# A change to a kernel

A Trainium2 kernel in raw Bass. Each change is traced through the code before it is run; then its result is given, and at the end why.

## The inputs

From the reference program:

~~~python
D_MODEL = 2048
BATCH = 1
SEQ = 256
DEPTH = 1
CHUNK = 64
MIX_WIDTH = D_MODEL
CONV_CH = MIX_WIDTH // 2
SSM_CH = MIX_WIDTH - CONV_CH
CONV_WIDTH = 31
SSM_GROUP_WIDTH = 16
SSM_GROUPS = SSM_CH // SSM_GROUP_WIDTH
SSM_STATE = 64
IN_COLS = 2 * CONV_CH + 2 * SSM_CH
N_GROUPS = 4
EXPERTS_PER_GROUP = 8
TOP_K = 2
D_EXPERT = 512
EPS = 1e-6
kernel_name = 'hymba_conformer_s5_hmoe_trunk'
~~~

The reference program's inputs, by name, type and shape:

~~~text
x: float32 [1, 256, 2048]
c: float32 [1, 2048]
w_ada: float32 [1, 2048, 12288]
b_ada: float32 [1, 12288]
norm1_g: float32 [1, 2048]
w_in: float32 [1, 2048, 4096]
conv_w: float32 [1, 31, 1024]
conv_b: float32 [1, 1024]
conv_ln_g: float32 [1, 1024]
conv_ln_b: float32 [1, 1024]
ssm_a_re: float32 [1, 64, 64]
ssm_a_im: float32 [1, 64, 64]
ssm_b_re: float32 [1, 64, 64, 16]
ssm_b_im: float32 [1, 64, 64, 16]
ssm_c_re: float32 [1, 64, 16, 64]
ssm_c_im: float32 [1, 64, 16, 64]
ssm_d: float32 [1, 1024]
ssm_log_dt: float32 [1, 64]
out_norm_conv_g: float32 [1, 1024]
out_norm_ssm_g: float32 [1, 1024]
w_out: float32 [1, 2048, 2048]
norm2_g: float32 [1, 2048]
router_group_w: float32 [1, 2048, 4]
router_group_b: float32 [1, 4]
router_expert_w: float32 [1, 4, 2048, 8]
router_expert_b: float32 [1, 4, 8]
exp_w_gate: float32 [1, 4, 8, 2048, 512]
exp_w_up: float32 [1, 4, 8, 2048, 512]
exp_w_down: float32 [1, 4, 8, 512, 2048]
final_norm_g: float32 [2048]
~~~

## The kernel

This version passes the check below. Parts that the changes do not touch are left out, as marked.

~~~python
import math
from contextlib import ExitStack
import concourse.bass as bass
from concourse import mybir
ALU = mybir.AluOpType
ACT = mybir.ActivationFunctionType
AX = mybir.AxisListType
F32 = mybir.dt.float32
I32 = mybir.dt.int32
U32 = mybir.dt.uint32
P = 128
D = 2048
T = 256
TT = T // P
KD = D // P
CH = 1024
CT_ = CH // P
TAPS = 31
PAD = TAPS - 1
G, HG, S = 64, 16, 64
PAIRS = G // 2
QUADS = PAIRS // 4
HALF = T // 2
NG, NE, F = 4, 8, 512
EXP = NG * NE
SLOTS = 64
BE = 4
NB = EXP // BE
JOBS = (T // SLOTS) * NB
N = 512
EPS = 1e-6
MAGIC = 1.5 * 2.0 ** 23
TWO_PI_DOWN = 6.283185
PI_DOWN = 3.1415925
# ... lines 35 to 37 left out
RING = 12
UNIT = 2048
A_UNITS, B_UNITS, C_UNITS, D_UNITS = 32, 96, 16, 48
B_ORDER = [8, 9, 10, 11, 0, 1, 2, 3, 4, 5, 6, 7]
def ring_use(n):
    if n < A_UNITS:
        return n % 8, n // 8
    r, s = divmod(n - A_UNITS, RING)
    s = B_ORDER[s]
    return s, r + (4 if s < 8 else 0)
D_BASE = A_UNITS + B_UNITS + C_UNITS
D_USES = [13 if s < 8 else 10 for s in range(RING)]
CHUNKS = [(2048, "u"), (1024, "gate"), (0, "value"), (1536, "gate"), (512, "value"), (2560, "u"),
          (3072, "out_gate"), (3584, "out_gate")]
FIRST_TILE = [0, 0, 0, 4, 4, 4, 0, 4]
U_CHUNKS, VALUE_CHUNKS = (0, 5), (2, 4)
ADA_PARTS = [2, 3, 4, 5]
DRIVE_AT = [4, 5, 7, 8, 24, 26, 28, 30]
READ_AT = [7, 8, 10, 11, 28, 30, 32, 34]
SUM_AT = [25, 27, 29]
SIDE_STEPS = 35
def side_jobs(g):
    return [("drive", q) for q in range(QUADS) if DRIVE_AT[q] == g] + \
        [("read", q) for q in range(QUADS) if READ_AT[q] == g] + \
        [("sum", n) for n in range(3) if SUM_AT[n] == g]
def tile_stored(q):
    return 2 * U_CHUNKS[q // 4] + (q % 4) // 2 + 1
def trunk(nc, a, out):
    ctx = ExitStack()
    with ctx:
        def sb(name, shape, dt=F32):
            return ctx.enter_context(nc.sbuf_tensor(name, shape, dt))
        def sem(name):
            return ctx.enter_context(nc.semaphore(name))
        ring = sb("ring", [P, RING, UNIT])
        KB = 256
        arena = sb("arena", [P, 122 * KB])
        def at(kb, words, parts=P):
            o = int(kb * KB)
            return arena[0:parts, o:o + words]
        hT = at(0, 16 * KB).rearrange("p (k t) -> p k t", k=KD)
        cosT = at(16, 16 * KB).rearrange("p (q t) -> p q t", q=PAIRS)
# ... lines 80 to 103 left out
        x1T = at(0, 16 * KB).rearrange("p (k t) -> p k t", k=KD)
        x1 = at(66, 16 * KB).rearrange("p (t d) -> p t d", t=TT)
        gate1 = at(82, 8 * KB)
        gtmp = at(90, 4 * KB).rearrange("p (b n) -> p b n", b=2)
        xT = at(16, 16 * KB).rearrange("p (k t) -> p k t", k=KD)
        acc = at(32, 16 * KB).rearrange("p (t d) -> p t d", t=TT)
        yexp = at(48, 8 * KB).rearrange("p (n c) -> p n c", n=4)
# ... lines 111 to 113 left out
        onehot = at(0, 2 * KB).rearrange("p (x s) -> p x s", x=TT * BE)
        pick = at(62, 2 * KB).rearrange("p (t s) -> p t s", t=TT)
        wpick = at(64, 2 * KB).rearrange("p (t s) -> p t s", t=TT)
        junk = at(2, 2 * KB)
# ... lines 118 to 125 left out
        g2 = sb("g2", [P, KD])
        mod = sb("mod", [P, 6, KD])
        bada = sb("bada", [P, 4, KD])
        own = sb("own", [P, 32])
# ... lines 130 to 147 left out
        def small(shape, dt_=F32, parts=P):
            words = math.prod(shape)
            v = arena[0:parts, place[0]:place[0] + words]
            place[0] += words
            if dt_ != F32:
                v = v.bitcast(dt_)
            if len(shape) == 2:
                v = v.rearrange("p (a b) -> p a b", a=shape[0])
            if len(shape) == 3:
                v = v.rearrange("p (a b c) -> p a b c", a=shape[0], b=shape[1])
            return v
        before = small([P])
        ones = small([P])
# ... lines 161 to 190 left out
        ps = ctx.enter_context(nc.psum_tensor("ps", [P, 8, N], F32))
        ab_dram = nc.dram_tensor("scale_shift_scratch", [2, D], F32, kind="Internal").ap()
        gate_dram = nc.dram_tensor("gate_scratch", [2, D], F32, kind="Internal").ap()
# ... lines 194 to 298 left out
        wpicks_ready = sem("weighted_picks_ready")
        gathered = sem("tokens_gathered")
        tok_even = sem("tokens_even_stored")
        tok_odd = sem("tokens_odd_stored")
        picks_turned = sem("picks_turned")
        scatter_ready = sem("scatter_ready")
# ... lines 305 to 325 left out
        def col(v):
            return v.rearrange("(p k) -> p k", k=KD)
        def b_unit(n):
            it, s = divmod(n, RING)
            u, kind = divmod(s, 3)
            if kind == 0:
                return ("in", it, u)
            m = it * 8 + 2 * u + kind - 1
            return ("ada", m // KD, m % KD)
        C_ORDER = [(n, q) for n in range(3) for q in (0, 1)] + [(n, q) for n in range(3) for q in (2, 3)] \
            + [(3, q) for q in range(4)]
        OUT_BANKS = [(0, 1), (4, 5), (2, 3), (0, 1)]
        block = ctx.enter_context(nc.Block())
        @block.sync
        def _(sp):
# ... lines 341 to 344 left out
            def start(n, s, dst, src):
                if s in last_user:
                    sp.wait_ge(consumed, last_user[s] + 1)
                last_user[s] = n
                sp.dma_start(dst, src).then_inc(landed[s], 16)
# ... lines 350 to 364 left out
            for m in range(C_UNITS):
# ... lines 366 to 368 left out
                if m == 8:
                    sp.wait_ge(side_done, QUADS)
                    sp.dma_start(x1, a["x"][0].rearrange("(t p) d -> p t d", p=P)).then_inc(x_again, 16)
                start(n, s, ring[:, s, :].rearrange("p (k n) -> p k n", k=4),
                      w_out[:, 4 * q:4 * q + 4, c * N:(c + 1) * N])
            def job_units(j, e0):
                m = 0
                for pr in range(2):
                    for stage in range(3):
                        for u in range(4):
                            for x in range(2):
                                s = m % RING
                                e = e0 + (2 * pr + x)
                                sp.wait_ge(consumed, j * D_UNITS + (D_BASE + m - RING + 1))
                                if stage < 2:
                                    w = (w_gate, w_up)[stage]
                                    src = w[bass.ds(e, 1), :, u * UNIT:(u + 1) * UNIT].rearrange("e p n -> (e p) n")
                                    dst = ring[:, s, :]
# ... lines 387 to 406 left out
        def _(pe):
            mm = nc.tensor.matmul
            def tr(dst, src, k):
                return nc.tensor.transpose(dst, src, ident[0:k, 0:k])
            def ada_unit(n, bank, k):
                s, u = ring_use(n)
                pe.wait_ge(landed[s], 16 * (u + 1))
                for j in range(4):
                    last = mm(ps[32 * j:32 * j + 32, bank, :], ccol[:, k:k + 1].to_broadcast([P, 32]), ring[:, s, j * N:(j + 1) * N],
                              start=(k == 0), stop=(k == KD - 1), skip_group_check=True)
                return last
            def turn_x(b):
                for k in (2 * b, 2 * b + 1):
                    for t in range(TT):
                        pe.wait_ge(x_normed, t + 1)
                        if b >= 4:
                            pe.wait_ge(x_stored, b - 3)
                        o = (k % 2) * T + t * P
                        last = tr(ps[:, 4 + b % 4, o:o + P], xr[:, t, k:D:KD], P)
                last.then_inc(x_turned, 1)
# ... lines 427 to 466 left out
            def channel_sum(n):
                pe.wait_ge(sum_consts, 1)
                pe.wait_ge(reduced, n + 1)
                if n < 3:
                    pe.wait_ge(side_stored, sum(g < SUM_AT[n] for g in READ_AT))
                    if n:
                        pe.wait_ge(sum_kept, n)
                else:
                    pe.wait_ge(drive_read, QUADS)
                mm(ps[:, 3 if n < 3 else 7, 0:T], mean_w, csum, start=True, stop=True).then_inc(sums, 1)
            def side(g):
                for job, q in side_jobs(g):
                    if job == "drive":
# ... lines 480 to 483 left out
                        for c in range(2):
                            for r in range(4):
                                last = mm(ps[:, 4 + r, c * T:(c + 1) * T], driveT[:, c, q, :], apart[:, r, :],
                                          start=True, stop=True)
                        last.then_inc(drive_done, 1)
                    elif job == "read":
# ... lines 490 to 495 left out
                        b = q % 2
                        mm(ps[:, 3, 0:T], skip[:, :], uT[:, q, :], start=True, stop=False, skip_group_check=True)
                        for c, w, x in ((0, 0, 0), (0, 1, 1), (1, 0, 1), (1, 1, 0)):
                            for r in range(4):
                                last = mm(ps[32 * r:32 * r + 32, 3, 0:T], readT[:, c, q, 32 * r:32 * r + 32],
                                          rot[:, b, w, r, x * T:(x + 1) * T], start=False,
                                          stop=(c == 1 and w == 1), skip_group_check=True)
                        last.then_inc(side_done, 1)
                    else:
                        channel_sum(q)
            for it in range(8):
                for u in range(4):
                    for kind in range(3):
                        n = A_UNITS + it * RING + 3 * u + kind
                        s, use = ring_use(n)
                        if kind == 0:
                            pe.wait_ge(landed[s], 16 * (use + 1))
                            for kk in range(4):
                                k = 4 * u + kk
                                if it == 0:
                                    pe.wait_ge(h_ready, k + 1)
                                for j in range(4):
                                    if k == 0 and it > 0 and j % 2 == 0:
                                        pe.wait_ge(chunk_stored, 2 * it - 1 + j // 2)
                                    last = mm(ps[:, j // 2, (j % 2) * T:(j % 2 + 1) * T],
                                              ring[:, s, kk * N + j * P:kk * N + (j + 1) * P], hT[:, k, :],
                                              start=(k == 0 and j % 2 == 0), stop=(k == KD - 1), skip_group_check=True)
                            last.then_inc(consumed, 1)
                            if u == 3:
# ... lines 525 to 537 left out
            def out_units(ms):
                for m in ms:
# ... lines 540 to 550 left out
                    if m == 6:
                        pe.wait_ge(ys_ready, CT_)
                    for kk in range(4):
                        for t in range(TT):
                            if m == 12 and kk == 0:
                                pe.wait_ge(x1_ready, t + 1)
                            first = q == 0 and kk == 0
                            end = q == 3 and kk == 3
                            last = mm(ps[:, OUT_BANKS[c][t], :], src[:, k0 + kk, t * P:(t + 1) * P],
                                      ring[:, s, kk * N:(kk + 1) * N], start=first, stop=end, skip_group_check=True)
                    last.then_inc(consumed, 1)
                    if q == 3:
                        pe.drain().then_inc(out_done, 1)
            def turn_x1(n):
                for t in range(TT):
                    pe.wait_ge(x1_ready, 2 * n + t + 1)
                    for h in range(2):
# ... lines 568 to 571 left out
                        for i in range(2):
                            k = 4 * n + 2 * h + i
                            last = tr(ps[:, 6 + h, i * T + t * P:i * T + (t + 1) * P], x1[:, t, k * P:(k + 1) * P], P)
                        if t == 1:
                            last.then_inc(x1_turned, 1)
            def logits(n):
                for k in range(4 * n, 4 * n + 4):
                    if k < 14:
                        pe.wait_ge(x1_kept, k // 2 + 1)
                    else:
                        pe.wait_ge(x1_last_kept, 1)
                    last = mm(ps[0:NG + EXP, 4, 0:T], wr[:, k, :], x1T[:, k, :], start=(k == 0), stop=(k == KD - 1),
                              skip_group_check=True)
                return last
            out_units([0])
            side(33)
            out_units([1])
            side(34)
            out_units([2, 3])
            channel_sum(3)
            out_units([4])
            pe.wait_ge(ab_landed, 16)
            tr(ps[:, 6, 0:2 * KD], ab_rows, 2 * KD).then_inc(ab_turned, 1)
            out_units(range(5, 10))
            turn_x1(0)
            out_units([10, 11])
            turn_x1(1)
            out_units([12, 13])
            turn_x1(2)
            pe.wait_ge(weights_ready, 1)
            pe.wait_ge(token_consts, 1)
            mm(ps[:, 5, 0:NG + EXP], ones, wrbs, start=True, stop=True).then_inc(lbias_done, 1)
            logits(0)
            logits(1)
            out_units([14, 15])
            logits(2)
            turn_x1(3)
            logits(3).then_inc(logits_done, 1)
            pe.wait_ge(logits_biased, 1)
            for t in range(TT):
                last = tr(ps[:, 1, t * 64:t * 64 + NG + EXP], lgT[:, t * P:(t + 1) * P], NG + EXP)
            last.then_inc(logits_turned, 1)
            pe.wait_ge(sel_ready, 1)
            mm(ps[:, 2, 0:EXP], before, sel[:, 0, 2, :], start=True, stop=True)
            mm(ps[:, 2, EXP:2 * EXP], before, sel[:, 1, 2, :], start=True, stop=False)
            mm(ps[:, 2, EXP:2 * EXP], ones, sel[:, 0, 2, :], start=False, stop=True).then_inc(rank_done, 1)
            mm(ps[:, 3, 0:EXP], ones, sel[:, 0, 2, :], start=True, stop=False)
            mm(ps[:, 3, 0:EXP], ones, sel[:, 1, 2, :], start=False, stop=True).then_inc(counts_done, 1)
            def job(j):
                def gather(pr, u):
                    for k in range(4 * u, 4 * u + 4):
                        if k >= 2:
                            pe.wait_ge((tok_even, tok_odd)[k % 2], j * 16 + 8 * pr + k // 2)
                        for t in range(TT):
                            last = mm(ps[:, 4 + k % 2, 0:P], x1[:, t, k:D:KD], pick[:, t, pr * P:(pr + 1) * P],
                                      start=(t == 0), stop=(t == 1))
                        last.then_inc(gathered, 1)
                pe.wait_ge(picks_ready, j + 1)
                m = 0
                for pr in range(2):
                    gather(pr, 0)
                    for stage in range(3):
                        if stage == 2:
                            pe.wait_ge(hidden_ready, j * 2 + pr + 1)
                            for i in range(4):
                                last = tr(ps[:, 4 + pr, i * P:(i + 1) * P], hid[:, i * P:(i + 1) * P], P)
                            last.then_inc(hidden_turned, 1)
                            pe.wait_ge(hidden_stored, j * 2 + pr + 1)
                        def combine(n):
                            pe.wait_ge(down_stored, j * 8 + pr * 4 + n + 1)
                            if n == 0 and pr == 0:
                                pe.wait_ge(scatter_ready, j + 1)
                            for t in range(TT):
                                if n or pr:
                                    pe.wait_ge(added, j * 16 + pr * 8 + 2 * n + t - 1)
                                mm(ps[:, 6 + t, :], wpickT[:, pr, t * P:(t + 1) * P], yexp[:, n, :],
                                   start=True, stop=True).then_inc(combined, 1)
                        for u in range(4):
                            if stage == 0:
                                if u == 1:
                                    gather(pr, 2)
                                if u == 2:
                                    gather(pr, 3)
                                if u == 3 and pr == 0:
                                    pe.wait_ge(wpicks_ready, j + 1)
                                    pe.wait_ge(added, j * 16)
                                    for p2 in range(2):
                                        for t in range(TT):
                                            last = tr(ps[:, 6 + p2, t * P:(t + 1) * P], wpick[:, t, p2 * P:(p2 + 1) * P], P)
                                    last.then_inc(picks_turned, 1)
                                pe.wait_ge(tok_even, j * 16 + 8 * pr + 2 * u + 2)
                                pe.wait_ge(tok_odd, j * 16 + 8 * pr + 2 * u + 2)
                            for x in range(2):
                                s = (m + x) % RING
                                pe.wait_ge(landed[s], j * 64 + 16 * (D_USES[s] + (m + x) // RING + 1))
                            for kk in range(4):
                                for x in range(2):
                                    s = (m + x) % RING
                                    half = slice(64 * x, 64 * x + 64)
                                    if stage < 2:
                                        k = 4 * u + kk
                                        slot = (2 * pr + x) * SLOTS
                                        last = mm(ps[half, stage, :], xT[:, k, slot:slot + SLOTS],
                                                  ring[:, s, kk * N:(kk + 1) * N], start=(k == 0),
                                                  stop=(k == KD - 1), skip_group_check=True)
                                    else:
                                        last = mm(ps[half, 2 + u % 2, :], hidT[:, kk, half],
                                                  ring[:, s, kk * N:(kk + 1) * N], start=(kk == 0),
                                                  stop=(kk == 3), skip_group_check=True)
                                    if kk == 3:
                                        last.then_inc(consumed, 1)
                            m += 2
                            if stage == 0 and u == 0:
                                gather(pr, 1)
                            if stage == 2:
                                pe.drain().then_inc(down_done, 1)
                                if u >= 1:
                                    combine(u - 1)
                        if stage < 2:
                            pe.drain().then_inc((gate_done, up_done)[stage], 1)
                        else:
                            combine(3)
            with pe.Fori(0, NB) as j:
                job(j)
            pe.wait_ge(jobs_ready, 1)
            n_jobs = pe.value_load(jobn[0:1, 0:1], min_val=NB, max_val=JOBS)
            with pe.If(n_jobs > NB):
                with pe.Fori(NB, n_jobs) as j:
                    job(j)
        @block.scalar
        def _(act):
            A = nc.scalar.activation
            for dst, src in (
                (ldt[:, :], a["ssm_log_dt"][0].rearrange("(r g) -> r g", g=2)),
                (prm[:, 0, :], a["ssm_a_re"][0].rearrange("(r g) s -> r (g s)", g=2)),
                (prm[:, 1, :], a["ssm_a_im"][0].rearrange("(r g) s -> r (g s)", g=2)),
                (bst[:, 0, :], a["ssm_b_re"][0].rearrange("(r g) s h -> r (g s h)", g=2)),
                (bst[:, 1, :], a["ssm_b_im"][0].rearrange("(r g) s h -> r (g s h)", g=2)),
                (cst[:, 0, :, :], a["ssm_c_re"][0].rearrange("(q g) h s -> (g h) q s", q=QUADS)),
                (cst[:, 1, :, :], a["ssm_c_im"][0].rearrange("(q g) h s -> (g h) q s", q=QUADS)),
                (cwst[0:TAPS, :], a["conv_w"][0]),
                (cwst[TAPS:TAPS + 1, :], a["conv_b"]),
                (vst[0:8, :], a["conv_ln_g"][0].rearrange("(c p) -> c p", p=P)),
                (vst[8:16, :], a["conv_ln_b"][0].rearrange("(c p) -> c p", p=P)),
                (vst[16:24, :], a["out_norm_conv_g"][0].rearrange("(c p) -> c p", p=P)),
                (vst[24:32, :], a["out_norm_ssm_g"][0].rearrange("(c p) -> c p", p=P)),
                (vst[32:40, :], a["ssm_d"][0].rearrange("(c p) -> c p", p=P)),
            ):
                act.dma_start(dst, src).then_inc(setup_landed, 16)
            for dst, src in (
                (g1[:, :], col(a["norm1_g"][0])),
                (g2[:, :], col(a["norm2_g"][0])),
# ... lines 724 to 745 left out
            act.wait_ge(angle_ready, 2)
            A(prm[:, 8, :], prm[:, 9, :], ACT.Sin, scale=-1.0, bias=halfpi[0:32, :]).then_inc(angle_ready, 1)
            def ada_copy(n):
                act.wait_ge(ada_done, n + 3)
                if n:
                    act.wait_ge(columns_ready, n)
                nc.scalar.copy(modrow[:, :], ps[:, 2, :]).then_inc(ada_copied, 1)
            act.wait_ge(phase_ready, 1)
            for b in range(8):
# ... lines 755 to 757 left out
                nc.scalar.copy(dst, ps[:, 4 + b % 4, :]).then_inc(bc_stored, 1)
            A(sinT, cosT, ACT.Sin, scale=TWO_PI_DOWN).then_inc(table_sin, 1)
            A(rot128[:, 1, :], rot128[:, 0, :], ACT.Sin, scale=TWO_PI_DOWN).then_inc(table_sin, 1)
            act.wait_ge(table_sin, 2)
            A(cosT, cosT, ACT.Abs).then_inc(table_abs, 1)
            A(rot128[:, 0, :], rot128[:, 0, :], ACT.Abs).then_inc(table_abs, 1)
            act.wait_ge(table_abs, 2)
            A(cosT, cosT, ACT.Sin, scale=-TWO_PI_DOWN, bias=halfpi[:, :]).then_inc(tables_ready, 1)
            A(rot128[:, 0, :], rot128[:, 0, :], ACT.Sin, scale=-TWO_PI_DOWN, bias=halfpi[:, :]).then_inc(tables_ready, 1)
            act.wait_ge(pads_ready, 1)
            KIND = {"u": (ACT.Copy, uT), "gate": (ACT.Sigmoid, zT[:, :, PAD:]), "value": (ACT.Copy, vals),
                    "out_gate": (ACT.Sigmoid, sgT)}
            for g in range(SIDE_STEPS):
                it, u = divmod(g, 4)
                if u == 3 and it < 8:
                    act.wait_ge(chunk_done, it + 1)
                    func, dst = KIND[CHUNKS[it][1]]
# ... lines 775 to 783 left out
                for job, q in side_jobs(g):
# ... lines 785 to 787 left out
                    if job == "sum":
# ... lines 789 to 791 left out
                        else:
                            if q == 2:
                                act.wait_ge(centred, 1)
                            A(stat[:, q % 2, :], ps[:, 3, 0:T], ACT.Sqrt, bias=eps[:, :]).then_inc(sum_kept, 1)
                if g + 1 in DRIVE_AT:
                    q = DRIVE_AT.index(g + 1)
# ... lines 798 to 807 left out
                if g == SUM_AT[1] + 1:
                    act.wait_ge(scaled, 1)
                    for c in range(CT_):
                        A(conv[:, c, :], conv[:, c, :], ACT.Silu, scale=vT[:, 0, c:c + 1],
                          bias=vT[:, 1, c:c + 1]).then_inc(swished, 1)
                    act.wait_ge(swished, CT_)
                    A(sq, conv, ACT.Square).then_inc(squares, 1)
                if g == 14:
                    act.wait_ge(parts_ready, 1)
                    act.dma_start(col(gate_dram[0]), mod[:, 2, :]).then_inc(gate_stored, 16)
                if g == 26:
                    act.wait_ge(parts_ready, 3)
                    for i, part in enumerate((4, 3)):
                        act.dma_start(col(ab_dram[i]), mod[:, part, :]).then_inc(ab_stored, 16)
                if g == 30:
                    act.wait_ge(ab_stored, 32)
# ... lines 824 to 840 left out
            act.wait_ge(scaled, 1)
            A(stat[:, 1, :], ps[:, 7, 0:T], ACT.Sqrt, bias=eps[:, :]).then_inc(sum_kept, 1)
            act.wait_ge(parts_ready, 4)
            act.dma_start(col(gate_dram[1]), mod[:, 5, :]).then_inc(gate_stored, 16)
            def turned(n, h):
                act.wait_ge(x1_turned, 2 * n + h + 1)
                nc.scalar.copy(x1T[:, 4 * n + 2 * h:4 * n + 2 * h + 2, :].rearrange("p k t -> p (k t)"),
                               ps[:, 6 + h, :]).then_inc(x1_kept, 1)
            def square_x1(c):
                for t in range(TT):
                    n = 2 * c + t
                    act.wait_ge(x1_ready, n + 1)
                    if n:
                        act.wait_ge(x1_squares, n)
                    A(x1sq, x1[:, t, c * N:(c + 1) * N], ACT.Square,
                      accum_out=ss[:, t * 4 + c:t * 4 + c + 1]).then_inc(x1_squares, 1)
            square_x1(0)
            square_x1(1)
            for c in range(3):
                for h in range(2):
                    turned(c, h)
                if c == 0:
                    square_x1(2)
            square_x1(3)
            turned(3, 0)
            act.wait_ge(n2_var, 1)
            A(rstd[:, 2:4], rstd[:, 0:2], ACT.Sqrt).then_inc(n2_root, 1)
            act.wait_ge(logits_done, 1)
            nc.scalar.copy(lgT[:, :], ps[0:NG + EXP, 4, 0:T]).then_inc(logits_biased, 1)
            act.wait_ge(exp_in, 1)
            A(rt[:, :, 0:4], rt[:, :, 0:4], ACT.Exp).then_inc(exp_done, 1)
            act.wait_ge(exp_in, 2)
            A(rt[:, :, 6:7], rt[:, :, 5:6], ACT.Exp).then_inc(exp_done, 1)
            act.wait_ge(counts_done, 1)
            nc.scalar.copy(counts, ps[:, 3, 0:EXP]).then_inc(counts_ready, 1)
            for t in range(TT):
                nc.scalar.copy(acc[:, t, :], x1[:, t, :]).then_inc(acc_ready, 1)
            act.wait_ge(gate_stored, 32)
            act.dma_start(gate2, gate_dram[1:2, :].to_broadcast([P, D])).then_inc(gate2_landed, 16)
            act.dma_start(fgain, a["final_norm_g"].rearrange("(o d) -> o d", o=1).to_broadcast([P, D])).then_inc(gain_landed, 16)
            def job(j):
                for pr in range(2):
                    for k in range(1, KD, 2):
                        act.wait_ge(gathered, j * 2 * KD + pr * KD + k + 1)
                        A(xT[:, k, pr * P:(pr + 1) * P], ps[:, 5, 0:P], ACT.Identity, scale=mod[:, 4, k:k + 1],
                          bias=mod[:, 3, k:k + 1]).then_inc(tok_odd, 1)
                    act.wait_ge(gate_done, j * 2 + pr + 1)
                    A(silu, ps[:, 0, :], ACT.Silu).then_inc(gate_silu, 1)
                    act.wait_ge(hidden_turned, j * 2 + pr + 1)
                    nc.scalar.copy(hidT.rearrange("p j s -> p (j s)"), ps[:, 4 + pr, :]).then_inc(hidden_stored, 1)
                for m in range(8):
                    n, t = divmod(m, 2)
                    act.wait_ge(added, j * 16 + 8 + m + 1)
                    act.wait_ge(fin_sq, j * 8 + m)
                    A(junk, acc[:, t, n * N:(n + 1) * N], ACT.Square, accum_out=ss[:, t * 4 + n:t * 4 + n + 1]).then_inc(fin_sq, 1)
            with act.Fori(0, NB) as j:
                job(j)
            act.wait_ge(jobs_ready, 1)
            n_jobs = act.value_load(jobn[0:1, 0:1], min_val=NB, max_val=JOBS)
            with act.If(n_jobs > NB):
                with act.Fori(NB, n_jobs) as j:
                    job(j)
            act.wait_ge(fin_var, 1)
            A(rstd[:, 2:4], rstd[:, 0:2], ACT.Sqrt).then_inc(fin_root, 1)
        @block.gpsimd
        def _(pool):
            gp_ = nc.gpsimd
            n = [0]
            def link(ins):
                n[0] += 1
                ins.then_inc(pool_order, 1)
                pool.wait_ge(pool_order, n[0])
            link(gp_.memset(ident[:, :], 0.0))
            link(gp_.affine_select(out=ident[:, :], in_=ident[:, :], compare_op=ALU.not_equal, fill=1.0, base=0,
                                   pattern=[[-1, P]], channel_multiplier=1))
            link(gp_.iota(iota_i, pattern=[[1, P]], base=0, channel_multiplier=0))
            link(gp_.iota(part_i, pattern=[[0, 1]], base=0, channel_multiplier=1))
            link(gp_.memset(halfpi[:, :], math.pi / 2))
            gp_.memset(eps[:, :], EPS).then_inc(consts_ready, 1)
            gp_.memset(at(114, 8 * KB), 0.0).then_inc(blocks_zero, 1)
            def diagonal(q):
                if q:
                    pool.wait_ge(side_done, q)
                gp_.tensor_scalar(skip[:, :], ident[:, :], vT[:, 4, q:q + 1], None, ALU.mult).then_inc(skip_ready, 1)
            def columns(n):
# ... lines 926 to 929 left out
                while w > 1:
                    link(gp_.tensor_tensor(row[:, 0:w, :], row[:, 0:w, :], row[:, w:2 * w, :], ALU.add))
                    w //= 2
                part = mod[:, ADA_PARTS[n], :]
                gp_.tensor_tensor(part, row[:, 0, :], row[:, 1, :], ALU.add).then_inc(columns_ready, 1)
                pool.wait_ge(columns_ready, n + 1)
# ... lines 936 to 944 left out
            def z_tiles(h):
                pool.wait_ge(chunk_stored, 2 * VALUE_CHUNKS[h] + 2)
                z = zT[:, 4 * h:4 * h + 4, PAD:]
                return gp_.tensor_tensor(z, z, vals, ALU.mult).then_inc(z_ready, 1)
            pool.wait_ge(bc_turned, 8)
            gp_.memset(apart, 0.0).then_inc(apart_zero, 1)
# ... lines 951 to 988 left out
            def row_sums(dst):
                w = JOBS // 2
                while w:
                    link(gp_.tensor_tensor(jm[:, :, 0:w], jm[:, :, 0:w], jm[:, :, w:2 * w], ALU.add))
                    w //= 2
                link(gp_.tensor_copy(dst, jm[:, :, 0]))
# ... lines 995 to 1007 left out
        def _(dve):
            V = nc.vector
            n = [0]
            def link(ins):
                n[0] += 1
                ins.then_inc(vec_order, 1)
                dve.wait_ge(vec_order, n[0])
# ... lines 1015 to 1033 left out
            def by_group(v):
                return v.rearrange("p (g s) -> p g s", g=2)
            V.tensor_tensor(by_group(red), by_group(re), dtb, ALU.mult).then_inc(decay_in, 1)
            link(V.tensor_tensor(by_group(ang), by_group(im), dtb, ALU.mult))
# ... lines 1038 to 1081 left out
            for c, (p1, p2, op) in enumerate(((b_re, b_im, ALU.subtract), (b_im, b_re, ALU.add))):
                link(V.tensor_tensor(m1, p1, fr, ALU.mult))
                link(V.tensor_tensor(m2, p2, fi, ALU.mult))
                for g in range(2):
                    half = slice(64 * g, 64 * g + 64)
                    ins = V.tensor_tensor(bdiag[half, c, :, g, :], m1[half], m2[half], op)
                    if c == 1 and g == 1:
                        ins.then_inc(bdiag_ready, 1)
                    else:
# ... lines 1091 to 1098 left out
            def columns(bank, part):
                dve.wait_ge(ada_done, bank + 1)
                link(V.tensor_tensor(modrow[:, :].rearrange("p (i k) -> p i k", k=KD),
                                     ps[:, bank, :].rearrange("p (i k) -> p i k", k=KD),
                                     own[:, :].unsqueeze(2).to_broadcast([P, 32, KD]), ALU.mult))
                link(V.tensor_reduce(mod[:, part, :], modrow[:, :].rearrange("p (i k) -> p k i", k=KD), AX.X, ALU.add))
            dve.wait_ge(late_landed, 16 * 4)
            columns(0, 1)
            link(V.tensor_tensor(mod[:, 1, :], mod[:, 1, :], bada1[:, 1, :], ALU.add))
            link(V.scalar_tensor_tensor(mod[:, 1, :], mod[:, 1, :], 1.0, g1[:, :], ALU.add, ALU.mult))
            dve.wait_ge(x_stored, 8)
            columns(1, 0)
            link(V.tensor_tensor(mod[:, 0, :], mod[:, 0, :], bada1[:, 0, :], ALU.add))
            for k in range(KD):
                V.tensor_scalar(hT[:, k, :], hT[:, k, :], mod[:, 1, k:k + 1], mod[:, 0, k:k + 1], ALU.mult,
                                ALU.add).then_inc(h_ready, 1)
            dve.wait_ge(bc_stored, 8)
# ... lines 1116 to 1173 left out
            def over_tiles(v):
                return v.unsqueeze(1).to_broadcast([P, CT_, T])
            def add_tiles(v):
                V.tensor_reduce(csum, v.rearrange("p c t -> p t c"), AX.X, ALU.add).then_inc(reduced, 1)
            def centre():
                dve.wait_ge(sum_kept, 1)
                V.tensor_tensor(conv, conv, over_tiles(stat[:, 0, :]), ALU.subtract).then_inc(centred, 1)
            def add_squares(n):
                dve.wait_ge(squares, n)
                dve.wait_ge(sums, n)
                add_tiles(sq)
            def scale_conv():
                dve.wait_ge(sum_kept, 2)
                dve.wait_ge(centred, 1)
                link(V.reciprocal(stat[:, 1, :], stat[:, 1, :]))
                V.tensor_tensor(conv, conv, over_tiles(stat[:, 1, :]), ALU.mult).then_inc(scaled, 1)
            def norm_conv():
                dve.wait_ge(sum_kept, 3)
                link(V.reciprocal(stat[:, 0, :], stat[:, 0, :]))
                for c in range(CT_):
                    V.scalar_tensor_tensor(conv[:, c, :], conv[:, c, :], vT[:, 2, c:c + 1], stat[:, 0, :], ALU.mult,
                                           ALU.mult).then_inc(yc_ready, 1)
# ... lines 1196 to 1225 left out
            for m in range(8):
                c, t = divmod(m, 2)
                if m == 4:
                    dve.wait_ge(wr_ready, 2)
                    scale, shift = (ab[:, i * KD:(i + 1) * KD].unsqueeze(2).to_broadcast([P, KD, NG + EXP]) for i in range(2))
                    link(V.tensor_tensor(wrb, wr, shift, ALU.mult))
                    link(V.tensor_reduce(wrbs, wrb.rearrange("p k e -> p e k"), AX.X, ALU.add))
                    V.tensor_tensor(wr, wr, scale, ALU.mult).then_inc(weights_ready, 1)
                dve.wait_ge(out_done, c + 1)
                link(V.tensor_tensor(gtmp[:, t, :], ps[:, OUT_BANKS[c][t], :], gate1[:, c * N:(c + 1) * N], ALU.mult))
                cc = slice(c * N, (c + 1) * N)
                V.tensor_tensor(x1[:, t, cc], x1[:, t, cc], gtmp[:, t, :], ALU.add).then_inc(x1_ready, 1)
                dve.wait_ge(x1_ready, m + 1)
            dve.wait_ge(x1_turned, 8)
# ... lines 1240 to 1275 left out
                                        ALU.mult, ALU.add))
            io = iota[:, 0:EXP].unsqueeze(1).to_broadcast([P, TT, EXP])
            for i in range(2):
                link(V.tensor_tensor(sel[:, :, i, :], io, rt[:, :, 8 + i:9 + i].to_broadcast([P, TT, EXP]), ALU.is_equal))
            V.tensor_tensor(sel[:, :, 2, :], sel[:, :, 0, :], sel[:, :, 1, :], ALU.add).then_inc(sel_ready, 1)
            dve.wait_ge(exp_done, 2)
            link(V.tensor_reduce(rt[:, :, 10:11], rt[:, :, 0:4], AX.X, ALU.add))
            link(V.tensor_scalar(rt[:, :, 11:12], rt[:, :, 6:7], 1.0, None, ALU.add))
            link(V.tensor_tensor(rt[:, :, 10:11], rt[:, :, 10:11], rt[:, :, 11:12], ALU.mult))
            link(V.reciprocal(rt[:, :, 12:13], rt[:, :, 10:11]))
            link(V.tensor_tensor(rt[:, :, 13:14], rt[:, :, 12:13], rt[:, :, 6:7], ALU.mult))
            dve.wait_ge(sel_ready, 1)
            for i in range(2):
                link(V.tensor_tensor(sel[:, :, i, :], sel[:, :, i, :], rt[:, :, 12 + i:13 + i].to_broadcast([P, TT, EXP]),
                                     ALU.mult))
            link(V.tensor_tensor(comb[:, :, :], sel[:, :, 0, :], sel[:, :, 1, :], ALU.add))
            dve.wait_ge(rank_done, 1)
            link(V.scalar_tensor_tensor(rank[:, :, :], ps[:, 2, 0:2 * EXP].rearrange("p (t e) -> p t e", t=TT), 1.0,
                                        sel[:, :, 2, :], ALU.add, ALU.mult))
            link(V.tensor_scalar(rank[:, :, :], rank[:, :, :], 1.0, None, ALU.subtract))
            JOB_STEPS = 4
            def job(j, e0, first_rank):
                c = [0]
                def step(ins):
                    c[0] += 1
                    ins.then_inc(job_order, 1)
                    dve.wait_ge(job_order, j * JOB_STEPS + c[0])
                ranks = rankc.rearrange("p t e -> p (t e)")
                if first_rank is None:
                    step(V.tensor_copy(rankc[:, :, :], rank[:, :, bass.ds(e0, BE)]))
                else:
                    step(V.tensor_scalar(rankc[:, :, :], rank[:, :, bass.ds(e0, BE)], first_rank, None, ALU.subtract))
                each = [P, TT * BE, SLOTS]
                step(V.tensor_tensor(onehot, iota[:, 0:SLOTS].unsqueeze(1).to_broadcast(each),
                                     ranks.unsqueeze(2).to_broadcast(each), ALU.is_equal))
                V.tensor_tensor(pick, onehot.rearrange("p (t e) s -> p t (e s)", t=TT),
                                rstd[:, 0:2].unsqueeze(2).to_broadcast([P, TT, BE * SLOTS]), ALU.mult).then_inc(picks_ready, 1)
                for pr in range(2):
                    for k in range(0, KD, 2):
                        dve.wait_ge(gathered, j * 2 * KD + pr * KD + k + 1)
                        V.tensor_scalar(xT[:, k, pr * P:(pr + 1) * P], ps[:, 4, 0:P], mod[:, 4, k:k + 1],
                                        mod[:, 3, k:k + 1], ALU.mult, ALU.add).then_inc(tok_even, 1)
                    if pr == 0:
                        step(V.tensor_copy(rankc[:, :, :], comb[:, :, bass.ds(e0, BE)]))
                        V.tensor_tensor(wpick.rearrange("p t (e s) -> p (t e) s", e=BE), onehot,
                                        ranks.unsqueeze(2).to_broadcast(each), ALU.mult).then_inc(wpicks_ready, 1)
                        dve.wait_ge(picks_turned, j + 1)
                        step(V.tensor_copy(wpickT[:, 0, :], ps[:, 6, 0:T]))
                        V.tensor_copy(wpickT[:, 1, :], ps[:, 7, 0:T]).then_inc(scatter_ready, 1)
                    dve.wait_ge(up_done, j * 2 + pr + 1)
                    dve.wait_ge(gate_silu, j * 2 + pr + 1)
                    V.tensor_tensor(hid, silu, ps[:, 1, :], ALU.mult).then_inc(hidden_ready, 1)
                    for n in range(5):
                        if n < 4:
                            if n == 0 and pr == 0:
                                dve.wait_ge(gate2_landed, 16)
                                dve.wait_ge(acc_ready, TT)
                            dve.wait_ge(down_done, j * 8 + pr * 4 + n + 1)
                            V.tensor_tensor(yexp[:, n, :], ps[:, 2 + n % 2, :], gate2[:, n * N:(n + 1) * N],
                                            ALU.mult).then_inc(down_stored, 1)
                        if n:
                            for t in range(TT):
                                m = 2 * (n - 1) + t
                                cc = slice((n - 1) * N, n * N)
                                dve.wait_ge(combined, j * 16 + pr * 8 + m + 1)
                                V.tensor_tensor(acc[:, t, cc], acc[:, t, cc], ps[:, 6 + t, :], ALU.add).then_inc(added, 1)
                                dve.wait_ge(added, j * 16 + pr * 8 + m + 1)
                assert c[0] == JOB_STEPS
            with dve.Fori(0, NB) as j:
                job(j, j * BE, None)
            dve.wait_ge(jobs_ready, 1)
            n_jobs = dve.value_load(jobn[0:1, 0:1], min_val=NB, max_val=JOBS)
            with dve.If(n_jobs > NB):
                with dve.Fori(NB, n_jobs) as j:
                    e0 = dve.value_load(jobi[0:1, bass.ds(j, 1)], min_val=0, max_val=EXP - BE)
                    job(j, e0, jobtab[:, 1, bass.ds(j, 1)])
            dve.wait_ge(gain_landed, 16)
            dve.wait_ge(fin_sq, n_jobs * 8)
            link(V.tensor_reduce(rstd[:, 0:2], ss[:, :].rearrange("p (t c) -> p t c", t=TT), AX.X, ALU.add))
            V.tensor_scalar(rstd[:, 0:2], rstd[:, 0:2], 1.0 / D, EPS, ALU.mult, ALU.add).then_inc(fin_var, 1)
# ... lines 1356 to 1362 left out
NAMES = ["x", "c", "w_ada", "b_ada", "norm1_g", "w_in", "conv_w", "conv_b", "conv_ln_g", "conv_ln_b", "ssm_a_re",
# ... lines 1364 to 1366 left out
def kernel(**inputs):
# ... lines 1368 to 1372 left out
    for name in NAMES:
        arr = np.ascontiguousarray(inputs[name])
        arrays[f"in_{name}"] = arr
        aps[name] = nc.dram_tensor(f"in_{name}", arr.shape, mybir.dt.from_np(arr.dtype), kind="ExternalInput").ap()
    out = nc.dram_tensor("out_x", [1, T, D], F32, kind="ExternalOutput").ap()
    trunk(nc, aps, out)
    got = run_bass_kernel_spmd(nc, [arrays], core_ids=[0])
    return got.results[0]["out_x"]
~~~

## The check

Each version is built for the chip and then run in the instruction-level simulator with its race detector on. The run must end, and the outputs must be finite and agree with the reference within bounds. A version can fail by a data race, a semaphore race, a deadlock, NaN or inf, wrong values, a read of memory that it has not written, or a refusal by the build. The simulator fills memory that was never written with NaN and refuses most reads of bytes that still belong to an earlier tile. The race detector takes semaphore waits and drains, with what follows from them, as order. Queue order serves between TensorE's matmuls and transposes, except in the row-tile case below; on another engine it does not order a compute instruction's write after an earlier compute instruction's read, whatever the distance. It also counts as data races, when nothing orders them, two engines on one PSUM bank and 32-partition quadrant, reads included; two matmuls from different row tiles of one tiling mode into one bank and quadrant; and two Pool instructions in which different Q7 cores both read or both write the same 16 partitions, the cores being counted from each operand's start partition. A wait on an engine's compute instruction covers its earlier compute instructions. Most reads of SBUF or PSUM bytes last written under another tensor's name are refused, padding included.

## Change 1, to the kernel above

~~~diff
--- before.py
+++ after.py
@@ -619,13 +619,13 @@
             mm(ps[:, 3, 0:EXP], ones, sel[:, 1, 2, :], start=False, stop=True).then_inc(counts_done, 1)
             def job(j):
                 def gather(pr, u):
-                    for k in range(4 * u, 4 * u + 4):
-                        if k >= 2:
-                            pe.wait_ge((tok_even, tok_odd)[k % 2], j * 16 + 8 * pr + k // 2)
+                    if u >= 2:
+                        pe.wait_ge((tok_even, tok_odd)[u % 2], j * 16 + 8 * pr + 4 * (u // 2))
+                    for kk in range(4):
                         for t in range(TT):
-                            last = mm(ps[:, 4 + k % 2, 0:P], x1[:, t, k:D:KD], pick[:, t, pr * P:(pr + 1) * P],
-                                      start=(t == 0), stop=(t == 1))
-                        last.then_inc(gathered, 1)
+                            last = mm(ps[:, 4 + u % 2, kk * P:(kk + 1) * P], x1[:, t, 4 * u + kk:D:KD],
+                                      pick[:, t, pr * P:(pr + 1) * P], start=(t == 0), stop=(t == 1))
+                    last.then_inc(gathered, 1)
                 pe.wait_ge(picks_ready, j + 1)
                 m = 0
                 for pr in range(2):
@@ -648,19 +648,16 @@
                                    start=True, stop=True).then_inc(combined, 1)
                         for u in range(4):
                             if stage == 0:
-                                if u == 1:
-                                    gather(pr, 2)
-                                if u == 2:
-                                    gather(pr, 3)
-                                if u == 3 and pr == 0:
+                                if u < 3:
+                                    gather(pr, u + 1)
+                                elif pr == 0:
                                     pe.wait_ge(wpicks_ready, j + 1)
                                     pe.wait_ge(added, j * 16)
                                     for p2 in range(2):
                                         for t in range(TT):
                                             last = tr(ps[:, 6 + p2, t * P:(t + 1) * P], wpick[:, t, p2 * P:(p2 + 1) * P], P)
                                     last.then_inc(picks_turned, 1)
-                                pe.wait_ge(tok_even, j * 16 + 8 * pr + 2 * u + 2)
-                                pe.wait_ge(tok_odd, j * 16 + 8 * pr + 2 * u + 2)
+                                pe.wait_ge((tok_even, tok_odd)[u % 2], j * 16 + 8 * pr + 4 * (u // 2) + 4)
                             for x in range(2):
                                 s = (m + x) % RING
                                 pe.wait_ge(landed[s], j * 64 + 16 * (D_USES[s] + (m + x) // RING + 1))
@@ -681,8 +678,6 @@
                                     if kk == 3:
                                         last.then_inc(consumed, 1)
                             m += 2
-                            if stage == 0 and u == 0:
-                                gather(pr, 1)
                             if stage == 2:
                                 pe.drain().then_inc(down_done, 1)
                                 if u >= 1:
@@ -880,10 +875,12 @@
             act.dma_start(fgain, a["final_norm_g"].rearrange("(o d) -> o d", o=1).to_broadcast([P, D])).then_inc(gain_landed, 16)
             def job(j):
                 for pr in range(2):
-                    for k in range(1, KD, 2):
-                        act.wait_ge(gathered, j * 2 * KD + pr * KD + k + 1)
-                        A(xT[:, k, pr * P:(pr + 1) * P], ps[:, 5, 0:P], ACT.Identity, scale=mod[:, 4, k:k + 1],
-                          bias=mod[:, 3, k:k + 1]).then_inc(tok_odd, 1)
+                    for u in (1, 3):
+                        act.wait_ge(gathered, j * 8 + pr * 4 + u + 1)
+                        for kk in range(4):
+                            k = 4 * u + kk
+                            A(xT[:, k, pr * P:(pr + 1) * P], ps[:, 5, kk * P:(kk + 1) * P], ACT.Identity,
+                              scale=mod[:, 4, k:k + 1], bias=mod[:, 3, k:k + 1]).then_inc(tok_odd, 1)
                     act.wait_ge(gate_done, j * 2 + pr + 1)
                     A(silu, ps[:, 0, :], ACT.Silu).then_inc(gate_silu, 1)
                     act.wait_ge(hidden_turned, j * 2 + pr + 1)
@@ -1311,10 +1308,12 @@
                 V.tensor_tensor(pick, onehot.rearrange("p (t e) s -> p t (e s)", t=TT),
                                 rstd[:, 0:2].unsqueeze(2).to_broadcast([P, TT, BE * SLOTS]), ALU.mult).then_inc(picks_ready, 1)
                 for pr in range(2):
-                    for k in range(0, KD, 2):
-                        dve.wait_ge(gathered, j * 2 * KD + pr * KD + k + 1)
-                        V.tensor_scalar(xT[:, k, pr * P:(pr + 1) * P], ps[:, 4, 0:P], mod[:, 4, k:k + 1],
-                                        mod[:, 3, k:k + 1], ALU.mult, ALU.add).then_inc(tok_even, 1)
+                    for u in (0, 2):
+                        dve.wait_ge(gathered, j * 8 + pr * 4 + u + 1)
+                        for kk in range(4):
+                            k = 4 * u + kk
+                            V.tensor_scalar(xT[:, k, pr * P:(pr + 1) * P], ps[:, 4, kk * P:(kk + 1) * P],
+                                            mod[:, 4, k:k + 1], mod[:, 3, k:k + 1], ALU.mult, ALU.add).then_inc(tok_even, 1)
                     if pr == 0:
                         step(V.tensor_copy(rankc[:, :, :], comb[:, :, bass.ds(e0, BE)]))
                         V.tensor_tensor(wpick.rearrange("p t (e s) -> p (t e) s", e=BE), onehot,
~~~

### Trace

1. The hunks, in order.
   - PE `gather`: it now takes a block `u` of four k values, writes columns `kk * P` of bank `4 + u % 2`, increments `gathered` once per block, and waits only for u >= 2.
   - PE stage 0: `gather(pr, u + 1)` is called for u < 3, the picks are turned at u = 3 with pr = 0, and there is one tok wait per u instead of two.
   - PE: the `gather(pr, 1)` call after the u = 0 matmuls is removed.
   - Act `job`: it handles blocks u = 1 and 3 from bank 5 into `xT` k 4–7 and 12–15, with `gathered` waits scaled by 8 and 4.
   - DVE `job`: it handles blocks u = 0 and 2 from bank 4 into k 0–3 and 8–11, with the same scaling.

2. Columns and bits in `gather`. For u = 0, kk = 0..3 the outputs are bank 4 columns 0–127, 128–255, 256–383 and 384–511. That is 512 fp32, exactly 2 KiB, so no output leaves its bank. Does `start=(t == 0)` of kk = 1 spoil kk = 0? By the Trainium skill's PSUM page, the first flag clears bits over the bank but not data, and a later matmul without the flag adds where the bit is set. The kk = 0 group has already run t = 0 and t = 1 and had its `stop` before kk = 1 starts. The t = 1 matmul of kk = 1 finds its own columns set by its own t = 0. No group is open when another starts, so every sum is complete.

3. Operand indices. The stationary operand is `x1[:, t, 4 * u + kk:D:KD]`, and with k = 4u + kk this is the old slice. For u = 3, kk = 3 it is 15:2048:16, 128 elements, with last index 2047. The readers use `k = 4 * u + kk` for the `xT` row and for the `mod` scale and shift, and read `kk * P:(kk + 1) * P`. Block 3, kk = 3 goes from bank 5 columns 384–511 to `xT[:, 15, ...]` with `mod[:, 4, 15:16]`. Blocks 0, 2 (DVE) and 1, 3 (Act) cover k = 0..15 once each.

4. Count of `gathered`. There are four increments per pr and eight per job. DVE waits at j = 0: pr 0 gives 1 and 3, pr 1 gives 5 and 7. Act: 2 and 4, then 6 and 8. At j = 3, pr = 1, u = 3 Act waits for 24 + 4 + 4 = 32, which is the last increment of that job. The second Fori starts at j = NB = 8: the first wait is 65, and 64 increments have gone before. The increment sits on the last matmul of the block. MATMULs complete in program order by the TensorE page, so it covers all four column groups.

5. Counts of `tok_even` and `tok_odd`. DVE does 2 blocks of 4 per pr, so 8 per pr and 16 per job. Act does the same. The base `j * 16 + 8 * pr` still fits. Trace of PE at j = 0, pr = 0:
   - `gather(0, 0)`: no wait, bank 4, gathered 1.
   - u = 0: `gather(0, 1)`, bank 5, gathered 2, then wait tok_even >= 4, then matmuls on k 0–3.
   - u = 1: `gather(0, 2)` waits tok_even >= 4, bank 4, gathered 3, then wait tok_odd >= 4, then matmuls on k 4–7.
   - u = 2: `gather(0, 3)` waits tok_odd >= 4, bank 5, gathered 4, then wait tok_even >= 8, then k 8–11.
   - u = 3: picks turned, then wait tok_odd >= 8, then k 12–15.
   
   Each wait names the engine that writes exactly those `xT` rows. Stage 1 reads all 16 rows after both 8s have been seen. For j = 3, pr = 1 the base is 56, the final waits are tok_even 64 and tok_odd 64, and these are the job's last increments.

6. Can PE write bank 4 while DVE still reads it? Block 2 waits for the fourth tok_even increment, which is carried by DVE's read of columns 384–511 of block 0. Block 3 does the same against Act in bank 5. DVE reads block 2 only after gathered 3. Among the gather blocks bank 4 belongs only to PE and DVE, bank 5 only to PE and Act, so the bank × quadrant rule holds for the gather blocks inside a pass.

7. Do blocks 0 and 1, which have no wait, collide with earlier users at a pass boundary? The hidden transposes write bank `4 + pr`. For pr = 0 they come after tok_even >= 8, so DVE has finished bank 4. Act's copy of bank 4 increments `hidden_stored`, and PE waits `j * 2 + pr + 1` before the stage 2 matmuls, so before `gather(1, 0)`. Bank 5 at `gather(1, 1)`: Act's block 3 reads were closed by tok_odd >= 8 at u = 3. For pr = 1 the transposes use bank 5, closed by hidden_stored j*2 + 2 before the next job, and bank 4's DVE reads were closed by tok_even >= 16 at u = 2. Both unwaited blocks are clear.

8. First job. Bank 4 held the logits, read by Act into `lgT`, and PE waited `logits_biased`. Bank 5 held `lbias`; the DVE lines that read it are left out, but `picks_ready` comes later on DVE, PE waits for it, and a wait covers that engine's earlier instructions. The wider columns add no new bank.

9. Ownership of `xT` rows moved between engines: k = 1 is now DVE's and k = 4 is Act's. Is there an unordered write after a read or write? In job j + 1, DVE's first write follows gathered (j + 1)*8 + 1, a PE instruction after all of job j's gate and up matmuls. The same holds for pr = 1, whose columns are 128–255. Each row keeps one writer from job to job. For older data at 16–32 KB such as `cosT`, both engines write only after a gather that itself follows `picks_ready`, so all of DVE's earlier work and what it waited on is covered. Act's later printed work touches `counts` (placement left out) and `acc` at 32 KB, outside `xT` for `acc`.

10. Is there a cycle? DVE block 2 needs gathered 3, which needs tok_even 4 (already given) and the u = 0 matmuls. Those need only landed units; the SP side waits on `consumed`, whose increments are unchanged (part of `job_units` is left out). Act block 3 needs gathered 4, which needs tok_odd 4. DVE reaches `wpick` after tok_even 8, which needs gather 2 only. PE waits `wpicks_ready` at u = 3, after gather 3 has been issued, so Act is not starved either. DVE then waits `picks_turned`, which PE gives before the u = 3 matmuls. `added >= j * 16` refers to the previous job. No edge points backwards.

11. `pick` reuse. DVE rewrites `pick` in job j + 1 after `combined` 16 of job j, which is a PE instruction after every gather. That closes the write after read. The removed per-k waits guarded only banks 4 and 5 and `xT`, and steps 5 to 7 cover these.

12. Semaphore races: `gathered`, `tok_even` and `tok_odd` each have one incrementing engine in the printed lines, and no clear is added. Legality: Act and DVE read fp32 PSUM at 512-byte multiples and write SBUF, and the `[P, 1]` scalars are unchanged. JOB_STEPS stays at 4, since no `step` was added or removed.

13. Weighing: no step leaves a fault. The riskiest new access is the unwaited `gather(pr, 1)` into bank 5, now moved ahead of the u = 0 matmuls. It is closed by the tok_odd wait at u = 3 together with `pe.wait_ge(hidden_stored, j * 2 + pr + 1)`. What remains uncertain is an unseen user of `gathered` or a small buffer under `xT` in the lines left out. The forecast is that the version passes.

Verdict before the run: it passes the check (chance of passing: 93 in 100).

### Result

The version passed the check.

## Why change 1 passed

A near version failed with a data race:

~~~text
PsumBankConflict: PSUM bank conflict (core 0): DVE READ(ps) and the earlier PE WRITE(ps) both use PSUM bank 4, partitions 0-31, and nothing orders them: the earlier instruction is PE instruction #1404 and engine DVE is only synchronized with PE instructions through #1396.
Prior Instruction I-2822 :  PE Matmult out=[dt.float32@ps_set+2304:[[4096, 128], [1, 128]]] in=[dt.float32@arena_set+16128:[[31232, 128], [1, 128]], dt.float32@arena_set+18948:[[31232, 128], [16, 128]]] start_tensor_calc=False stop_tensor_calc=True tile_size=(128, 128) tile_position=(0, 0)  update:S[tokens_gathered]++1
[cut]
~~~

From that version to this one (the hunks that bear on the fault; one other is left out):

~~~diff
--- before.py
+++ after.py
@@ -619,14 +619,12 @@
             mm(ps[:, 3, 0:EXP], ones, sel[:, 1, 2, :], start=False, stop=True).then_inc(counts_done, 1)
             def job(j):
-                def quarter(k):
-                    return ps[:, 4 + k % 2, (k // 2 % 4) * P:(k // 2 % 4 + 1) * P]
                 def gather(pr, u):
-                    for k in range(4 * u, 4 * u + 4):
-                        if k >= 8:
-                            pe.wait_ge((tok_even, tok_odd)[k % 2], j * 16 + 8 * pr + k // 2 - 3)
+                    if u >= 2:
+                        pe.wait_ge((tok_even, tok_odd)[u % 2], j * 16 + 8 * pr + 4 * (u // 2))
+                    for kk in range(4):
                         for t in range(TT):
-                            last = mm(quarter(k), x1[:, t, k:D:KD], pick[:, t, pr * P:(pr + 1) * P],
-                                      start=(t == 0), stop=(t == 1))
-                        last.then_inc(gathered, 1)
+                            last = mm(ps[:, 4 + u % 2, kk * P:(kk + 1) * P], x1[:, t, 4 * u + kk:D:KD],
+                                      pick[:, t, pr * P:(pr + 1) * P], start=(t == 0), stop=(t == 1))
+                    last.then_inc(gathered, 1)
                 pe.wait_ge(picks_ready, j + 1)
                 m = 0
@@ -879,8 +876,10 @@
             def job(j):
                 for pr in range(2):
-                    for k in range(1, KD, 2):
-                        act.wait_ge(gathered, j * 2 * KD + pr * KD + k + 1)
-                        A(xT[:, k, pr * P:(pr + 1) * P], ps[:, 5, (k // 2 % 4) * P:(k // 2 % 4 + 1) * P], ACT.Identity, scale=mod[:, 4, k:k + 1],
-                          bias=mod[:, 3, k:k + 1]).then_inc(tok_odd, 1)
+                    for u in (1, 3):
+                        act.wait_ge(gathered, j * 8 + pr * 4 + u + 1)
+                        for kk in range(4):
+                            k = 4 * u + kk
+                            A(xT[:, k, pr * P:(pr + 1) * P], ps[:, 5, kk * P:(kk + 1) * P], ACT.Identity,
+                              scale=mod[:, 4, k:k + 1], bias=mod[:, 3, k:k + 1]).then_inc(tok_odd, 1)
                     act.wait_ge(gate_done, j * 2 + pr + 1)
                     A(silu, ps[:, 0, :], ACT.Silu).then_inc(gate_silu, 1)
@@ -1310,8 +1309,10 @@
                                 rstd[:, 0:2].unsqueeze(2).to_broadcast([P, TT, BE * SLOTS]), ALU.mult).then_inc(picks_ready, 1)
                 for pr in range(2):
-                    for k in range(0, KD, 2):
-                        dve.wait_ge(gathered, j * 2 * KD + pr * KD + k + 1)
-                        V.tensor_scalar(xT[:, k, pr * P:(pr + 1) * P], ps[:, 4, (k // 2 % 4) * P:(k // 2 % 4 + 1) * P], mod[:, 4, k:k + 1],
-                                        mod[:, 3, k:k + 1], ALU.mult, ALU.add).then_inc(tok_even, 1)
+                    for u in (0, 2):
+                        dve.wait_ge(gathered, j * 8 + pr * 4 + u + 1)
+                        for kk in range(4):
+                            k = 4 * u + kk
+                            V.tensor_scalar(xT[:, k, pr * P:(pr + 1) * P], ps[:, 4, kk * P:(kk + 1) * P],
+                                            mod[:, 4, k:k + 1], mod[:, 3, k:k + 1], ALU.mult, ALU.add).then_inc(tok_even, 1)
                     if pr == 0:
                         step(V.tensor_copy(rankc[:, :, :], comb[:, :, bass.ds(e0, BE)]))
~~~

The easiest place to break is a bank that PE still fills while its reader has started. One block now puts four k values into one bank, and `last.then_inc(gathered, 1)` stands after the `kk` loop. DVE's wait `j * 8 + pr * 4 + u + 1` therefore passes only when all eight matmuls of the block are done. The next block in that bank waits for four more `tok_even` or `tok_odd`, that is, for the last read of the bank.

The near version incremented `gathered` per k, let k = 0 to 7 go without a wait, and put k = 0, 2, 4, 6 in quarters of bank 4. Offset 2304 is bank 4 (2048) plus 256, quarter 2. The `x1` operand, 18948 − 16896 = 2052, is t = 1, k = 4. PE #1396 is eight earlier, likely the k = 0, t = 1 matmul, so the DVE read is likely that of k = 0. Its columns are disjoint from the write, but the bank and quadrant are the same.

The deciding rule, two engines on one PSUM bank and 32-partition quadrant unordered, reads included, comes from the check's statement and the message. The Trainium skill's PSUM page states the same hazard for the chip. The kernel before the change kept it with a wait for every k >= 2, so one k at a time used each bank.

The trace in hindsight. The forecast was right. Steps 4 and 6 decided it: the single increment on the block's last matmul covers all four column groups, and block 2 or 3 waits for the fourth read of the bank. Step 7 closed the unwaited blocks 0 and 1 at pass and job boundaries. Steps 8, 9, 10 and 12 touched left-out lines (the `lbias` reader, the placement of `counts`, part of `job_units`, other users of `gathered`); the pass settles for the simulator that none of them breaks this version. The trace did not name outright the hazard the near version shows, a reader starting while PE fills other columns of its bank, though steps 4 and 6 close it.

To carry over. When several matmul outputs are packed into one PSUM bank and 32-partition quadrant for another engine to read, check that the reader's wait covers every write there that does not itself wait for the read, and that the next write waits for the last read; disjoint columns do not help.
